# A change to a kernel

A Trainium2 kernel in raw Bass. Each change is traced through the code before it is run; then its result is given, and at the end why.

## The inputs

From the reference program:

~~~python
D_MODEL = 2048
BATCH = 1
SEQ = 256
DEPTH = 2
FFN_HIDDEN = ((8 * D_MODEL + 3 * 256 - 1) // (3 * 256)) * 256
SC_WIDTH = D_MODEL // 2
SC_KERNEL = 3
DN_HEADS = 8
DN_HEAD_DIM = 128
DN_WIDTH = DN_HEADS * DN_HEAD_DIM
DN_CONV = 4
DN_CHUNK = 64
HY_WIDTHS = [SC_WIDTH, SC_WIDTH, SC_WIDTH, 3 * DN_WIDTH, DN_WIDTH, DN_HEADS, DN_HEADS]
HY_COLS = sum(HY_WIDTHS)
NSA_HEADS = 16
NSA_KV_HEADS = 4
NSA_HEAD_DIM = 128
NSA_KV_WIDTH = NSA_KV_HEADS * NSA_HEAD_DIM
CMP_BLOCK = 32
CMP_STRIDE = 16
CMP_HIDDEN = 2 * NSA_HEAD_DIM
SEL_BLOCK = 64
N_SELECT = 16
WINDOW = 512
SEL_Q_BLOCK = 16
WIN_Q_BLOCK = 128
NSA_WIDTHS = [NSA_HEADS * NSA_HEAD_DIM] + [NSA_KV_WIDTH] * 6 + [3 * NSA_HEADS]
NSA_COLS = sum(NSA_WIDTHS)
ATTN_SCALE = NSA_HEAD_DIM ** -0.5
ROPE_THETA = 10000.0
LN_EPS = 1e-5
NORM_EPS = 1e-6
NEG_INF = -1e30
DEEPNORM_ALPHA = (2 * DEPTH) ** 0.25
DEEPNORM_BETA = (8 * DEPTH) ** -0.25
N_EVEN = (DEPTH + 1) // 2
N_ODD = DEPTH // 2
~~~

The reference program's inputs, by name, type and shape:

~~~text
x: float32 [1, 256, 2048]
positions: int32 [1, 256]
ln_mix_g: float32 [2, 2048]
ln_mix_b: float32 [2, 2048]
ln_ffn_g: float32 [2, 2048]
ln_ffn_b: float32 [2, 2048]
ffn_w_in: float32 [2, 2048, 11264]
ffn_w_out: float32 [2, 5632, 2048]
hy_w_in: float32 [1, 2048, 7184]
sc_conv_w: float32 [1, 3, 1024]
dn_conv_w: float32 [1, 4, 3072]
dn_a_log: float32 [1, 8]
dn_dt_bias: float32 [1, 8]
dn_norm_w: float32 [1, 128]
hy_w_out: float32 [1, 2048, 2048]
nsa_w_in: float32 [1, 2048, 5168]
cmp_pos_k: float32 [1, 32, 128]
cmp_w1_k: float32 [1, 4096, 256]
cmp_w2_k: float32 [1, 256, 128]
cmp_pos_v: float32 [1, 32, 128]
cmp_w1_v: float32 [1, 4096, 256]
cmp_w2_v: float32 [1, 256, 128]
nsa_w_out: float32 [1, 2048, 2048]
~~~

## The kernel

This version passes the check below. Parts that the changes do not touch are left out, as marked.

~~~python
from contextlib import ExitStack
import numpy as np
import concourse.bass as bass
from concourse import mybir
F32 = mybir.dt.float32
F32R = mybir.dt.float32r
I32 = mybir.dt.int32
ALU = mybir.AluOpType
ACT = mybir.ActivationFunctionType
AX = mybir.AxisListType
ds = bass.ds
P = 128
D = 2048
KT = D // P
SEQ = 256
NT = SEQ // P
# ... lines 17 to 19 left out
CH = 512
# ... lines 21 to 23 left out
NH, NG = 16, 4
# ... lines 25 to 27 left out
NCMP = SEQ // STRIDE - CMPB // STRIDE + 1
# ... lines 29 to 43 left out
def at(c, i=None, per=0):
    return c if i is None else i * per + c
class Plan:
    def __init__(self):
        self.slab, self.chunk = {}, {}
        s = c = 0
        for name, slabs, chunks in (
            ("qkv", 24, 6), ("ba", 1, 1), ("sc", 24, 6), ("z0", 4, 1), ("z1", 4, 1), ("out0", 16, 0),
            ("ffn0", 88, 22), ("fout0", FT, 0),
            ("vs", 4, 1), ("kc", 4, 1), ("vc", 4, 1), ("gates", 1, 1), ("w1k", 4, 1), ("kvk", 4, 1), ("w1v", 4, 1), ("kv", 8, 2),
            ("q", 16, 4), ("out1", 16, 0),
            ("ffn1", 88, 22), ("fout1", FT, 0),
        ):
            self.slab[name], self.chunk[name] = s, c
            s, c = s + slabs, c + chunks
def trunk(nc, x_in, positions, ln_mix_g, ln_mix_b, ln_ffn_g, ln_ffn_b, ffn_w_in, ffn_w_out,
# ... lines 60 to 63 left out
    S, C = plan.slab, plan.chunk
    ctx = ExitStack()
    with ctx:
        def sem(name):
            return ctx.enter_context(nc.semaphore(name))
        place = [16512]
        def sb(name, shape, dt=F32, offset=None):
            size = 4 * int(np.prod(shape[1:]))
            if offset is None:
                offset = place[0]
                place[0] += (size + 31) // 32 * 32
            return nc.alloc_sbuf_tensor_at(name, shape, dt, offset=offset)
        raw = sb("raw", [P, RAW_SLOTS, 2048])
# ... lines 77 to 84 stand in the diff
        a_hi = sb("a_hi", [P, 4, SEQ], F32R)
        a_lo = sb("a_lo", [P, 4, SEQ], F32R)
        big_at = place[0]
        big = sb("big", [P, 12288])
        yt_at = place[0]
        yt = sb("yt", [P, KT, SEQ])
        gb_at = place[0]
        gb = sb("gb", [P, 2, D])
        ident = sb("ident", [P, P])
        ones = sb("ones", [P, P])
        upper = sb("upper", [P, P])
        neg_lower = sb("neg_lower", [P, P])
        blk_mask = sb("blk_mask", [P, len(BLOCKS), P])
        on_blocks = sb("on_blocks", [P, 4, 2 * BASE])
        low_half = sb("low_half", [P, 6])
        pick_blocks = sb("pick_blocks", [P, NCG])
        pick_gates = sb("pick_gates", [P, 3 * NH])
        lnT = sb("lnT", [P, 2, KT])
        stats = sb("stats", [P, NT, 4, 6])
        mv = sb("mv", [P, NT, 2])
        rstd = sb("rstd", [P, NT])
        nmr = sb("nmr", [P, NT])
        eps_ln = sb("eps_ln", [P, 1])
        eps_nm = sb("eps_nm", [P, 1])
        half_pi = sb("half_pi", [P, 1])
        sm = sb("sm", [P, 16, 16])
        misc_w = sb("misc_w", [P, 136])
        used = 0
        def part(n, shape_str=None, **kw):
            nonlocal used
            v = big[:, used:used + n]
            used += n
            assert used <= 12288
            return v.rearrange(shape_str, **kw) if shape_str else v
        qkvT = part(24 * SEQ, "p (f t) -> p f t", f=24)
# ... lines 120 to 125 left out
        vT_flat = big[:, 16 * SEQ:24 * SEQ]
        gb_flat = gb[:, :, :].rearrange("p a n -> p (a n)")
        dn_more = sb("dn_more", [P, 3, 2048], offset=x_at)
        row_more = sb("row_more", [P, SEQ + P], offset=a_at)
        beta_feature, gc_row = row_more[P - 32:P, 0:SEQ], row_more[0:NT * DNH, SEQ:SEQ + P]
# ... lines 131 to 146 left out
        base_in = sb("base_in", [P, 16, 2 * BASE], offset=a_at + 4 * 512)
        base_out = base_flat[:, 1536:2048].rearrange("p (m c) -> p m c", m=16)
        conv_in = gb_flat[:, 0:2048].rearrange("p (a f t) -> p a f t", a=2, f=4)
        conv_out = gb_flat[:, 2048:3072].rearrange("p (f t) -> p f t", f=4)
        ba_out = yt[:, KT - 1, :]
        norm_sq, norm_q = (gb_flat[:, n:n + 512].rearrange("p (h d) -> p h d", h=4) for n in (3072, 3584))
        hT = big[:, 0:FT * SEQ].rearrange("p (f t) -> p f t", f=FT)
# ... lines 154 to 156 left out
        used = 0
        qT = part(NH * SEQ, "p (h t) -> p h t", h=NH)
        ksT = part(2 * NG * SEQ, "p (b h t) -> p b h t", b=2, h=NG)
        gates_out = ksT[:, 0, 0, :]
        vs = part(2 * NT * 512, "p (b t n) -> p b t n", b=2, t=NT)
        kcT = part(2 * NG * SEQ, "p (b h t) -> p b h t", b=2, h=NG)
# ... lines 163 to 181 left out
        sc_more = sb("sc_more", [P, 2048], offset=a_at)
        sc_buf = [[base[:, 1024 * n:1024 * n + 1024] for n in range(2)] for base in (gb_flat, sc_more)]
        pT_buf = [gb_flat[:, 2048 + 1024 * n:3072 + 1024 * n].rearrange("p (k m) -> p k m", k=2) for n in range(2)]
        kc_flat = kcT.rearrange("p b h t -> p (b h t)")
# ... lines 186 to 188 left out
        gates = sm[:, 8:14, :].rearrange("p a b -> p (a b)").rearrange("p (t n) -> p t n", t=NT)
        blk_at = (gb_at, big_at)
        blk = [sb(f"blk{b}", [P, CMPB, 2 * NCG], F32R, offset=blk_at[b]) for b in range(2)]
        SLOT = 4 * 2048
        spare_at = [big_at + SLOT * k for k in range(6)] + [a_at] + [at_ + SLOT * k for at_ in (yt_at, xt_at, xt_at + 2 * SLOT) for k in range(2)]
        spare_hi = [sb(f"spare_hi{k}", [P, 1024], F32R, offset=v) for k, v in enumerate(spare_at)]
        spare_lo = [sb(f"spare_lo{k}", [P, 1024], F32R, offset=v + SLOT // 2) for k, v in enumerate(spare_at)]
# ... lines 196 to 201 stand in the diff
        half_used = sem("half_used")
        a_hi_ready, a_lo_ready = sem("a_hi_ready"), sem("a_lo_ready")
        pair_free = [sem(f"pair_free{n}") for n in range(2)]
        sp_ready = [sem(f"sp_ready{n}") for n in range(4)]
        sp_free = [sem(f"sp_free{n}") for n in range(4)]
        x_in_sem, xt_in, small_in, nsa_in, w2_in = sem("x_in_sem"), [sem(f"xt_in{q}") for q in range(8)], sem("small_in"), sem("nsa_in"), sem("w2_in")
        gb_in, out_done = sem("gb_in"), sem("out_done")
        consts, pool_chain, x_scaled = sem("consts"), sem("pool_chain"), sem("x_scaled")
        dve, act_done = sem("dve"), sem("act_done")
        var_ready, std_ready, nmr_ready, x_normed = sem("var_ready"), sem("std_ready"), sem("nmr_ready"), sem("x_normed")
        xt_hi_ready, xt_lo_ready = sem("xt_hi_ready"), sem("xt_lo_ready")
        stage_free, silu_done = sem("stage_free"), sem("silu_done")
        hT_ready = sem("hT_ready")
        bank_whole, xT_ready, yt_by_act, yt_by_dve = sem("bank_whole"), sem("xT_ready"), sem("yt_by_act"), sem("yt_by_dve")
        ident_ready, out_ready = sem("ident_ready"), sem("out_ready")
        out_by_pool = sem("out_by_pool")
        base_in_ready = sem("base_in_ready")
        gc_row_ready, gc_out, gc_in, beta_out, beta_in = sem("gc_row_ready"), sem("gc_out"), sem("gc_in"), sem("beta_out"), sem("beta_in")
        for_act, for_pe, from_act, gb_free = sem("for_act"), sem("for_pe"), sem("from_act"), sem("gb_free")
        block = ctx.enter_context(nc.Block())
        def pair(c):
            return bank[2 * (c % 2)], bank[2 * (c % 2) + 1]
# ... lines 224 to 232 left out
        for t, hh in units:
            uses([("kk", t, hh), ("kq", t, hh)])
# ... lines 235 to 269 left out
        N_GATES = 3 * NH
# ... lines 271 to 277 left out
        def wait_sp(eng, name, i=None, per=0):
            eng.wait_ge(sp_ready[K[name] % 4], at(K[name] // 4 + 1, i, per // 4))
# ... lines 280 to 301 left out
        def weights_of(h):
            if h in spared:
                return spare_hi[spared[h]][:, :], spare_lo[spared[h]][:, :]
            return w_hi[:, h % HL_SLOTS, :], w_lo[:, h % HL_SLOTS, :]
# ... lines 306 to 349 left out
        def _(sp):
            def slab(s, src, view, i=None, per=0):
                if s >= RAW_SLOTS:
                    sp.wait_ge(w_lo_ready, at(2 * (s - RAW_SLOTS) + 2, i, 2 * per))
# ... lines 354 to 358 left out
            def small(name, w):
                lo = w.shape[-1] - P
                slab(S[name], w[:, lo:lo + P].rearrange("(k p) n -> p k n", p=P),
                     lambda v: v.rearrange("p (k n) -> p k n", k=KT))
            def chunk(s, w, col, i=None, per=0):
                for quad in range(4):
                    slab(s + quad, cols(w, quad, col), as_in, i, per)
# ... lines 366 to 378 left out
            for p in range(8):
                quad, hf = divmod(p, 2)
# ... lines 381 to 383 left out
                sp.dma_start(as_in(raw[:, quad, :])[:, 2 * hf:2 * hf + 2, :], cols(w, quad, slice(3 * SC, 3 * SC + CH))[:, 2 * hf:2 * hf + 2, :])\
                  .then_inc((slab_in if hf else first_in)[quad], 16)
# ... lines 386 to 430 left out
        def _(pool):
# ... lines 432 to 507 left out
            if stop != "l0":
# ... lines 509 to 518 left out
                pool.tensor_tensor(v, v, gb[:, 1, cols], ALU.add).then_inc(out_by_pool, 1)
# ... lines 520 to 528 left out
        def _(act):
            h_next = [0]
            def halves(count, i=None, per=0):
                for _ in range(count):
# ... lines 533 to 537 left out
                    elif h % 2 == 0:
                        act.wait_ge(slab_in[h // 2 % RAW_SLOTS], at(16 * (h // 2 // RAW_SLOTS + 1), i, 2 * per))
                    if before_in_slot[h] is not None:
                        act.wait_ge(half_used, at(before_in_slot[h] + 1, i, per))
                    if h in all_split:
                        act.wait_ge(a_lo_ready, all_split[h])
                    if h in gates_halves:
                        src = half_of(h).rearrange("p (k n) -> p k n", n=P)[:, :, P - N_GATES:]
                        act.activation(gates_of(h)[:, :, 0:N_GATES], src, ACT.Copy).then_inc(w_hi_ready, 1)
                    else:
                        act.activation(weights_of(h)[0], half_of(h), ACT.Copy).then_inc(w_hi_ready, 1)
# ... lines 549 to 553 left out
            def chunk_in(c, i=None, per=0):
                act.wait_ge(half_used, at(chunk_end[c], i, 16 * per))
                return pair(c)
            def early_split(name, kt):
# ... lines 558 to 561 left out
                act.activation(xt_hi[:, kt, :], outer_src(name)[:, kt, :], ACT.Copy).then_inc(a_hi_ready, 1)
# ... lines 563 to 569 left out
            def outer(name, n):
                src = outer_src(name)
                def split(kt, i=None):
                    act.wait_ge(half_used, at(2 * (S[name] + kt) - 6, i, 8))
                    col = kt if i is None else ds(i * 4 + kt, 1)
                    s_ = src[:, col, :]
                    act.activation(a_hi[:, kt % 4, :], s_, ACT.Copy).then_inc(a_hi_ready, 1)
                def quad(kt, i=None):
# ... lines 578 to 608 left out
            def turned_hi(n, t, q):
# ... lines 610 to 614 left out
                act.activation(xt_hi[:, kts, tok], yt[:, kts, tok], ACT.Copy).then_inc(xt_hi_ready, 1)
# ... lines 616 to 637 left out
            def ffn(layer):
                c0 = C[f"ffn{layer}"]
                def gate(c, n, i=None):
                    b = chunk_in(c, i, 2)
                    if n:
                        act.wait_ge(pair_free[(c - 1) % 2], at((c - 1) // 2 + 1, i, 2))
                    for t in range(NT):
                        ins = act.activation(sg[:, t, :], b[t][:, :], ACT.Silu)
                    ins.then_inc(pair_free[c % 2], 1)
# ... lines 647 to 660 left out
            def last_cols(name, n):
                return sp_bank(name)[:, 0:SEQ].rearrange("p (t m) -> p t m", t=NT)[:, :, P - n:]
            halves(1)
            for p in range(8):
                act.wait_ge(xt_in[p], 16)
                act.activation(xt_hi[:, 2 * p:2 * p + 2, :], yt[:, 2 * p:2 * p + 2, :], ACT.Copy).then_inc(xt_hi_ready, 1)
                if p < 7:
                    halves(1)
            def qkv_turn(k, i=None):
# ... lines 670 to 681 stand in the diff
            act.activation(ba_out, chunk_in(C["ba"])[0][:, 0:SEQ], ACT.Copy).then_inc(pair_free[C["ba"] % 2], 1)
            n_from = [0]
            def done(ins):
                n_from[0] += 1
                ins.then_inc(from_act, 1)
            def square(u):
                act.activation(norm_sq, qkvT[:, 2 * u:2 * u + 2, :].rearrange("p f (a t) -> p (f a) t", a=2),
# ... lines 689 to 697 left out
            for j in range(2):
                for n in range(3):
                    m = 3 * j + n
                    if m == 0:
                        halves(8)
                        wait_sp(act, ("ba",))
                        act.activation(sm[:, 0:NT, :], last_cols(("ba",), 2 * DNH), ACT.Copy).then_inc(sp_free[K[("ba",)] % 4], 1)
# ... lines 705 to 724 left out
                    if n == 0:
                        c = C["sc"] + 3 * j
                        b = chunk_in(c)
                        act.wait_ge(stage_free, 7 + j)
                        for a in range(2):
                            ins = act.activation(conv_in[:, j, 2 * a:2 * a + 2, :],
                                                 b[a][:, :].rearrange("p (f t) -> p f t", f=2), ACT.Copy)
                        ins.then_inc(pair_free[c % 2], 1)
# ... lines 733 to 739 left out
            def put(name, dst, n=512):
                wait_sp(act, name)
                act.activation(dst, sp_bank(name)[:, 0:n].rearrange("p (h d) -> p h d", h=4), ACT.Copy)\
                   .then_inc(sp_free[K[name] % 4], 1)
            def z_out(j):
                c = C["z0"] + j
                b = chunk_in(c)
                for t in range(NT):
                    ins = act.activation(z_tok[:, t, 4 * j:4 * j + 4, :], b[t][:, :].rearrange("p (h d) -> p h d", h=4), ACT.Silu)
                ins.then_inc(pair_free[c % 2], 1)
# ... lines 750 to 773 left out
            for n in range(len(BLOCKS)):
                for t, hh in units:
                    if n == len(BLOCKS) - 1:
                        name = ("g", t, n, hh)
                        wait_sp(act, name)
                        act.activation(tiles_of(t, hh)[5][H:, :, 0:H], in_halves(sp_bank(name))[H:], ACT.Copy)\
# ... lines 780 to 785 left out
                if n < len(BLOCKS) - 1:
                    halves(1)
                    for t, hh in units:
                        name, T = ("tT", t, n, hh), tiles_of(t, hh)[3]
                        if n == len(BLOCKS) - 2:
                            wait_sp(act, name)
                            act.activation(T[0:H, :, 0:H], in_halves(sp_bank(name))[0:H], ACT.Copy).then_inc(sp_free[K[name] % 4], 1)
# ... lines 793 to 826 left out
            late_halves("out0", KT)
# ... lines 828 to 832 left out
            def rotary_tables():
                act.wait_ge(for_act, 23)
                for r, n in ((slice(0, P), slice(0, 2)), (slice(0, NCG), slice(2, 3))):
# ... lines 836 to 839 left out
                    act.activation(sv[:, :, half_n:], angle[r, n, :], ACT.Sin)
                    done(act.activation(cv[:, :, half_n:], turns[r, n, :], ACT.Sin, bias=half_pi[r], scale=-1.0))
            def keep_values(n, c):
                b = chunk_in(c)
                for t in range(NT):
                    ins = act.activation(vs[:, n, t, :], b[t][:, :], ACT.Copy)
                ins.then_inc(pair_free[c % 2], 1)
# ... lines 847 to 856 stand in the diff
            halves(8)
            keys_or_values(1, C["vc"])
            halves(2)
            c = C["gates"]
            act.activation(gates_out[0:2 * N_GATES], chunk_in(c)[0][0:2 * N_GATES, 0:SEQ], ACT.Copy).then_inc(pair_free[c % 2], 1)
            halves(4)
            wait_sp(act, ("gates",))
# ... lines 864 to 869 left out
            def put_sums(c):
                act.activation(cmp_h[0:2 * NCG], chunk_in(c)[0][0:2 * NCG, 0:CMPH], ACT.Copy).then_inc(pair_free[c % 2], 1)
            def rope_stage(c, n_for):
                b = chunk_in(c)
                act.wait_ge(for_act, n_for)
                for t in range(NT):
                    ins = act.activation(rope_in[:, t, :], b[t][:, :], ACT.Copy)
                ins.then_inc(pair_free[c % 2], 1)
# ... lines 878 to 892 left out
            act.activation(vcmp[0:NCMP], sp_bank(name)[0:NCMP, :].rearrange("p (g d) -> p g d", g=NG), ACT.Copy)\
# ... lines 894 to 912 left out
            def compressed_T(g, t):
                name = ("cT", g, t)
                wait_sp(act, name)
                act.activation(pT_cmp[0:NCMP], sp_bank(name)[0:NCMP, :], ACT.Copy).then_inc(sp_free[K[name] % 4], 1)
            def branches_T(g, t):
                for b in range(2):
                    for k in range(t + 1):
                        name = ("pT", g, t, b, k)
                        wait_sp(act, name)
                        act.activation(pT_buf[b][:, k, :], sp_bank(name)[:, :], ACT.Copy).then_inc(sp_free[K[name] % 4], 1)
# ... lines 923 to 967 left out
            late_halves("out1", KT)
# ... lines 969 to 976 left out
        def _(dv):
            h_next = [0]
            n_own, n_pe, n_act = [0], [0], [0]
            def own(ins, i=None, per=0):
                n_own[0] += 1
                ins.then_inc(dve, 1)
                dv.wait_ge(dve, at(n_own[0], i, per))
# ... lines 984 to 994 left out
            def halves(count, i=None, per=0):
                for _ in range(count):
# ... lines 997 to 999 left out
                    hi, lo = weights_of(h)
                    src = half_of(h)
                    if h in gates_halves:
                        src = src.rearrange("p (k n) -> p k n", n=P)[:, :, P - N_GATES:]
                        hi, lo = (gates_of(h)[:, :, n * N_GATES:(n + 1) * N_GATES] for n in range(2))
                    dv.wait_ge(w_hi_ready, at(h + 1, i, per))
                    dv.tensor_tensor(lo, src, hi.bitcast(F32), ALU.subtract).then_inc(w_lo_ready, 1)
# ... lines 1007 to 1009 left out
                with dv.Fori(0, n) as i:
                    body(i)
                assert n_own[0] == o + per_own
                n_own[0] += (n - 1) * per_own
                h_next[0] += (n - 1) * per_halves
            def chunk_in(c, i=None, per=0):
                dv.wait_ge(half_used, at(chunk_end[c], i, 16 * per))
# ... lines 1017 to 1022 stand in the diff
                return ap.unsqueeze(2).to_broadcast([ap.shape[0], ap.shape[1], n])
            def early_split(name, kt):
                dv.wait_ge(a_hi_ready, A0[name] + kt + 1)
                dv.tensor_tensor(xt_lo[:, kt, :], outer_src(name)[:, kt, :], xt_hi[:, kt, :].bitcast(F32), ALU.subtract)\
                  .then_inc(a_lo_ready, 1)
            def late_halves(name, n):
                for kt in range(EARLY[name]):
# ... lines 1030 to 1034 left out
            def outer(name, n, between, turn):
                src = outer_src(name)
                def split(kt, i=None):
                    dv.wait_ge(a_hi_ready, at(A0[name] + kt + 1, i, 4))
                    col = kt if i is None else ds(i * 4 + kt, 1)
# ... lines 1040 to 1042 left out
                def quad(kt, i=None, turn=None):
                    for j in range(4):
                        if kt + j + 2 < n:
                            split(kt + j + 2, i)
                        for k in range(2 if kt + j < n - 2 or i is not None else 0):
# ... lines 1048 to 1054 left out
                quad(0, None, turn)
                loop_over(n // 4 - 3, 8, lambda i: quad(4, i))
                quad(n - 8)
                quad(n - 4)
            def moments(n, t, c):
                if 4 * t + c < 7:
                    dv.wait_ge(bank_whole, 7 * n + 4 * t + c + 1)
                else:
                    dv.wait_ge(half_used, 2 * (S[("out0", "fout0", "out1", "fout1")[n]] + (FT if n % 2 else KT)))
                v = x[:, t, c * CH:(c + 1) * CH]
                own(dv.scalar_tensor_tensor(v, v, ALPHA, acc_bank(n, t, c)[:, :], ALU.mult, ALU.add))
# ... lines 1066 to 1076 left out
            def turned_y(n, t, q):
# ... lines 1078 to 1080 left out
                for a in range(4):
                    kt = 4 * q + a
                    ins = dv.tensor_scalar(yt[:, kt, tok], src[:, a * P:(a + 1) * P], lnT[:, 0, kt:kt + 1], lnT[:, 1, kt:kt + 1],
                                           ALU.mult, ALU.add)
                ins.then_inc(yt_by_dve, 1)
            def turned_lo(n, t, q):
                kts, tok = feature(t, q)
                dv.wait_ge(xt_hi_ready, 8 + turn_no(n, t, q))
                dv.tensor_tensor(xt_lo[:, kts, tok], yt[:, kts, tok], xt_hi[:, kts, tok].bitcast(F32), ALU.subtract)\
                  .then_inc(xt_lo_ready, 1)
# ... lines 1091 to 1128 left out
            def result(t, cols):
                v = x[:, t, cols]
                own(dv.scalar_tensor_tensor(v, v, mv[:, t, 0:1], gb[:, 0, cols], ALU.subtract, ALU.mult))
                dv.scalar_tensor_tensor(v, v, rstd[:, t:t + 1], gb[:, 1, cols], ALU.mult, ALU.add).then_inc(out_ready, 1)
# ... lines 1133 to 1150 left out
            def ffn(layer):
                c0 = C[f"ffn{layer}"]
                def up(n):
                    c = c0 + 2 * n + 1
                    chunk_staged(c - 1)
                    b = chunk_in(c)
# ... lines 1157 to 1160 left out
                    ins.then_inc(pair_free[c % 2], 1)
                def turn(n, k):
                    if k == 0:
                        chunk_staged(c0 + 2 * n + 1)
                    a, c = divmod(k, 4)
                    tok, feat = slice(32 * a, 32 * a + 32), slice(32 * c, 32 * c + 32)
                    src = hid[tok, :, :].rearrange("p t (f n) -> p t f n", f=4)[:, :, :, feat]
                    dst = hT[feat, 4 * n:4 * n + 4, :].rearrange("p f (t m) -> p t f m", t=NT)[:, :, :, tok]
                    ins = dv.transpose(dst, src)
# ... lines 1170 to 1192 left out
            for p in range(8):
                v = slice(2 * p, 2 * p + 2)
                dv.wait_ge(xt_hi_ready, p + 1)
                dv.tensor_tensor(xt_lo[:, v, :], yt[:, v, :], xt_hi[:, v, :].bitcast(F32), ALU.subtract).then_inc(xt_lo_ready, 1)
# ... lines 1197 to 1199 left out
            own(dv.tensor_reduce(low_half[:, 4:5], low_half[:, 0:4], AX.X, ALU.add))
# ... lines 1201 to 1203 left out
            def conv(dst, src, w, taps, i=None, per=0, per_halves=0):
                for tap in range(taps):
                    for f in range(4):
                        wv = w(f, taps - 1 - tap)
                        if tap == 0:
                            ins = dv.tensor_scalar(dst[:, f, :], src[:, f, :], wv, None, ALU.mult)
                        else:
                            ins = dv.scalar_tensor_tensor(dst[:, f, tap:], src[:, f, 0:SEQ - tap], wv, dst[:, f, tap:],
                                                          ALU.mult, ALU.add)
                    if tap < taps - 1:
                        own(ins, i, per)
                    if tap == 1:
                        halves(1, i, per_halves)
                ins.then_inc(stage_free, 1)
            def qkv_turn(k, i=None):
# ... lines 1219 to 1225 stand in the diff
                    f0 = 8 * k + 4 * j
                    conv(qkvT[:, f0:f0 + 4, :] if i is None else qkvT[:, ds(i * 8 + f0, 4), :], conv_in[:, j, :, :], w, DNK, i, 6, 16)
            qkv_turn(0)
            loop_over(2, 16, lambda i: qkv_turn(1, i), per_own=6)
            halves(2)
            s_, abs_, g_ = sm[:, 15, :], sm[:, 8, :], sm[:, 3, :]
            gc_, ngc, egc, nbe, beta, kdec = sm[:, 4, :], sm[:, 5, :], sm[:, 6, :], sm[:, 7, :], sm[:, 2, :], sm[:, 14, 8:16]
# ... lines 1233 to 1246 left out
            for j in range(2):
# ... lines 1248 to 1253 left out
                chunk_staged(c)
                b = chunk_in(c + 1)
                for a in range(2):
                    v = conv_in[:, j, 2 * a:2 * a + 2, :].rearrange("p f t -> p (f t)")
                    ins = dv.tensor_tensor(v, v, b[a][:, :], ALU.mult)
                ins.then_inc(pair_free[(c + 1) % 2], 1)
                dv.wait_ge(pair_free[(c + 1) % 2], (c + 1) // 2 + 1)
                conv(conv_out, conv_in[:, j, :, :], lambda f, tap: misc_w[:, 96 + 3 * (4 * j + f) + tap:97 + 3 * (4 * j + f) + tap], SCK)
                if j == 0:
                    halves_and_units(2, 4)
                else:
                    wait_sp_read(dv, ("ba",))
                    own(dv.tensor_tensor(th(s_), sm[:, 0:2, 8:16], bc(misc_w[:, 128:136], NT), ALU.add))
# ... lines 1267 to 1269 left out
                    own(dv.scalar_tensor_tensor(s_, s_, 0.0, sm[:, 9, :], ALU.max, ALU.add))
# ... lines 1271 to 1283 left out
                b = chunk_in(c + 2)
# ... lines 1285 to 1287 left out
                ins.then_inc(pair_free[(c + 2) % 2], 1)
            dv.wait_ge(gc_in, 16)
            for t, hh in units:
                Dt = tiles_of(t, hh)[0]
                ins = dv.tensor_tensor(Dt, Dt, bc(neg_lower[:, :], 4), ALU.add)
# ... lines 1293 to 1310 left out
            for t, hh in units:
# ... lines 1312 to 1314 left out
                wait_sp(dv, ("kk", t, hh))
                sp_out(dv.tensor_tensor(AT, sp4(("kk", t, hh)), Dt, ALU.mult), ("kk", t, hh))
                wait_sp_read(dv, ("kk", t, hh))
# ... lines 1318 to 1415 left out
            for hh in range(2):
# ... lines 1417 to 1419 left out
                sp_out(dv.tensor_tensor(AT, AT, sp4(name), ALU.add), name)
# ... lines 1421 to 1429 left out
            late_halves("out0", KT)
# ... lines 1431 to 1441 left out
            rows = [(slice(0, P), slice(0, 2)), (slice(0, NCG), slice(2, 3))]
            for r, n in rows:
# ... lines 1444 to 1447 left out
                own(dv.tensor_scalar(tv, av, float(1 / (2 * np.pi)), ROUND, ALU.mult, ALU.add))
                own(dv.tensor_scalar(tv, tv, ROUND, None, ALU.subtract))
                for part_ in (TWO_PI_1, TWO_PI_2, TWO_PI_3):
                    own(dv.scalar_tensor_tensor(av, tv, -part_, av, ALU.mult, ALU.add))
# ... lines 1452 to 1458 left out
            def block_sum(b, hf):
                lo = slice(16 * hf, 16 * hf + 16)
                for g in range(NG):
                    src = kcT[:, b, g, 16 * hf:16 * hf + 16 * NCMP].rearrange("p (n l) -> p l n", l=16)
                    ins = dv.tensor_tensor(blk_sum[:, lo, g * NCMP:(g + 1) * NCMP], src, over(posT[:, b, lo], NCMP), ALU.add)
                own(ins)
            def block_hi(b):
                own(dv.tensor_copy(blk[b][:, :, 0:NCG], blk_sum))
# ... lines 1467 to 1473 stand in the diff
            block_hi(0)
            block_lo(0)
            halves(6)
            dv.wait_ge(from_act, 21)
            n_from[0] = 21
            hd = DH // 2
# ... lines 1480 to 1487 stand in the diff
            block_hi(1)
            halves(1)
            block_lo(1)
            halves(4)
            dv.wait_ge(for_pe, FP[("blocks", 1)])
            name = ("kcmp",)
            wait_sp(dv, name)
            kb = sp_bank(name)
            rows_ = slice(0, NCG)
# ... lines 1497 to 1501 left out
            to_pe(dv.tensor_tensor(ra, ra, rb, ALU.add), ("keys",))
            halves(1)
            def rope(c):
                chunk_staged(c)
# ... lines 1506 to 1514 left out
                dv.tensor_tensor(rope_a, rope_a, rope_b, ALU.add).then_inc(for_pe, 1)
            def put_T(k, dst):
                for a in range(2):
                    dv.wait_ge(sp_ready[(k + a) % 4], (k + a) // 4 + 1)
                    dv.tensor_copy(dst(a), bank[4 + (k + a) % 4][:, :].rearrange("p (h t) -> p h t", h=2)).then_inc(sp_free[(k + a) % 4], 1)
# ... lines 1520 to 1534 left out
            def scores(g, t):
# ... lines 1536 to 1540 left out
                sp_out(dv.scalar_tensor_tensor(sc_cmp[t], v, SCALE, bc(neg_cmp[:, t, :], HPG), ALU.mult, ALU.add), name)
                wait_sp_read(dv, name)
                to_act(dv.tensor_reduce(nmax[:, 0:4], sc_cmp[t], AX.X, ALU.max, negate=True))
                for b in range(2):
                    v = sc_buf[t][b][:, 0:HPG * kn].rearrange("p (h n) -> p h n", h=HPG)
                    hp = HPG // (t + 1)
                    for k in range(t + 1):
                        name = ("s", g, t, b, k)
                        wait_sp(dv, name)
                        mask = neg_upper.rearrange("p a n -> p (a n)")[:, SEQ - kn:SEQ]
                        sp_out(dv.scalar_tensor_tensor(v[:, hp * k:hp * k + hp, :], sp_bank(name)[:, :].rearrange("p (h n) -> p h n", h=hp),
                                                       SCALE, bc(mask, hp), ALU.mult, ALU.add), name)
# ... lines 1553 to 1564 left out
            def branches(g, t):
# ... lines 1566 to 1568 left out
                for b, name in enumerate((("co", g, t), ("po", g, t, 0), ("po", g, t, 1))):
                    wait_sp(dv, name)
                    for h in range(HPG):
# ... lines 1572 to 1574 left out
                        else:
                            ins = dv.scalar_tensor_tensor(o_buf[:, h, :], sp4(name)[:, h, :], w, o_buf[:, h, :], ALU.mult, ALU.add)
# ... lines 1577 to 1624 left out
            late_halves("out1", KT)
# ... lines 1626 to 1629 left out
        def _(pe):
            n_pe = [0]
            def sp_use(name, i=None, per=0):
                k = K[name]
                if k >= 4:
                    pe.wait_ge(sp_free[k % 4], at(k // 4, i, per // 4))
                return bank[4 + k % 4]
            def sp_done(ins, name):
                ins.then_inc(sp_ready[K[name] % 4], 1)
            def handed(name):
                pe.wait_ge(for_pe, FP[name])
            def used(ins, h=None):
                ins.then_inc(half_used, 1)
            def passes(dst, l_hi, l_lo, r_hi, r_lo, start, stop, shared=False):
# ... lines 1644 to 1649 stand in the diff
                for kk in range(2):
                    kt = 4 * quad + 2 * hf + kk
                    cols = slice(kk * CH, (kk + 1) * CH)
                    hi, lo = (w[:, cols] for w in weights_of(h))
                    if by_token:
                        for t in range(NT):
                            v = slice(t * P, (t + 1) * P)
                            ins = passes(b[t][:, :], xt_hi[:, kt, v], xt_lo[:, kt, v], hi, lo, kt == 0, kt == KT - 1)
                    else:
                        for f in range(4):
                            v = slice(f * P, (f + 1) * P)
                            ins = passes(b[f // 2][:, f % 2 * SEQ:(f % 2 + 1) * SEQ], hi[:, v], lo[:, v],
                                         xt_hi[:, kt, :], xt_lo[:, kt, :], kt == 0 and f % 2 == 0, kt == KT - 1, True)
                used(ins)
            def slab_in_chunk(s, quad, b, by_token, i, per, m, after):
                for hf in range(2):
                    if m is not None:
                        pe.wait_ge(xt_lo_ready, 2 * quad + hf + 1)
                    half_in_chunk(s, quad, hf, b, by_token, i, per)
                    if 2 * quad + hf + 1 in (after or {}):
                        after[2 * quad + hf + 1]()
            def chunk(s, c, by_token, i=None, per=0, between=None, m=None, after=None):
                if c >= 2:
                    pe.wait_ge(pair_free[c % 2], at(c // 2, i, per // 2))
                b = pair(c)
                if between:
                    after = {2: between}
                for quad in range(4):
                    slab_in_chunk(s, quad, b, by_token, i, 4 * per, m, after)
            def small(s, c):
                if c >= 2:
                    pe.wait_ge(pair_free[c % 2], c // 2)
                b = pair(c)[0]
                for hf in range(2):
                    h = 2 * s + hf
                    pe.wait_ge(w_lo_ready, h + 1)
                    for kk in range(KT // 2):
                        kt = hf * (KT // 2) + kk
                        cols = slice(kk * P, (kk + 1) * P)
                        ins = passes(b[:, 0:SEQ], w_hi[:, h % HL_SLOTS, cols], w_lo[:, h % HL_SLOTS, cols],
                                     xt_hi[:, kt, :], xt_lo[:, kt, :], kt == 0, kt == KT - 1)
                    used(ins)
            def both_parts(b, n, stacked, m, r_hi, r_lo, start, stop):
                def hi():
                    return pe.matmul(b[0:2 * m, 0:n], stacked[:, 0:2 * m], r_hi, start=start, stop=stop)
                def lo():
                    return pe.matmul(b[0:m, 0:n], stacked[:, 0:m], r_lo, start=False, stop=False)
                if stop:
                    lo()
                    return hi()
                hi()
                return lo()
            def stacked_gates():
                c = C["gates"]
                pe.wait_ge(pair_free[c % 2], c // 2)
                b = pair(c)[0]
                for hf, h in enumerate(gates_halves):
                    pe.wait_ge(w_lo_ready, h + 1)
                    for kk in range(KT // 2):
                        kt, w = hf * (KT // 2) + kk, gates_of(h)[:, kk, :]
                        ins = both_parts(b, SEQ, w, N_GATES, xt_hi[:, kt, :], xt_lo[:, kt, :], kt == 0, kt == KT - 1)
                    used(ins)
            def gates_T():
                c, name = C["gates"], ("gates",)
                pe.wait_ge(pair_free[c % 2], c // 2 + 1)
# ... lines 1715 to 1720 left out
            def small_T(name, c, src):
                pe.wait_ge(pair_free[c % 2], c // 2 + 1)
# ... lines 1723 to 1726 left out
            def outer(name, n):
# ... lines 1728 to 1730 left out
                for hf, t in ((0, 0), (1, 0), (1, 1), (0, 1)):
                    h = 2 * S[name] + hf
                    pe.wait_ge(w_lo_ready, h + 1)
                    if hf == 0:
                        pe.wait_ge(pair_free[(c + t) % 2], (c + t - 2) // 2 + 1)
# ... lines 1736 to 1751 left out
            def outer_tile(name, norm, kt, tokens, i=None):
                pe.wait_ge(a_lo_ready, at(A0[name] + kt + 1, i, 4))
                hi, lo = act_tile(name, kt)
                for hf in range(2):
                    h = 2 * (S[name] + kt) + hf
                    pe.wait_ge(w_lo_ready, at(h + 1, i, 8))
                    for cc in range(2):
                        for t in tokens:
                            v = slice(t * P, (t + 1) * P)
                            w = [part_[:, cc * CH:(cc + 1) * CH] for part_ in weights_of(h)]
                            ins = passes(acc_bank(norm, t, 2 * hf + cc)[:, :], hi[:, v], lo[:, v], *w, False, False)
                    if tokens[-1] == NT - 1:
                        used(ins)
            def outer_tail(name, norm, n):
                h0 = 2 * (S[name] + n - 2)
                for t in range(NT):
                    v = slice(t * P, (t + 1) * P)
                    outer_tile(name, norm, n - TAIL, [t])
                    for c in range(4):
                        hf, cols = c // 2, slice(c % 2 * CH, (c % 2 + 1) * CH)
                        for k in range(2):
                            kt, h = n - 2 + k, h0 + 2 * k + hf
                            hi, lo = act_tile(name, kt)
                            pe.wait_ge(w_lo_ready, h + 1)
                            pe.wait_ge(a_lo_ready, A0[name] + kt + 1)
                            w = [part_[:, cols] for part_ in weights_of(h)]
                            ins = passes(acc_bank(norm, t, c)[:, :], hi[:, v], lo[:, v], *w, False, k == 1)
# ... lines 1779 to 1799 left out
            def head(n):
                s, b = S[HEAD[n]], pair(C[HEAD[n]])
                def tokens_of(t, quad):
                    pe.wait_ge(xt_lo_ready, 8 + turn_no(n, t, quad))
                    for hf in range(2):
                        h = 2 * (s + quad) + hf
                        pe.wait_ge(w_lo_ready, h + 1)
                        for kk in range(2):
                            kt, v = 4 * quad + 2 * hf + kk, slice(t * P, (t + 1) * P)
                            w = [part_[:, kk * CH:(kk + 1) * CH] for part_ in weights_of(h)]
                            ins = passes(b[t][:, :], xt_hi[:, kt, v], xt_lo[:, kt, v], *w, kt == 0, kt == KT - 1)
                        if t:
                            used(ins)
                        elif hf == 0 and quad >= 2:
                            x_tile_T(n, 1, 2 * quad - 4)
                            x_tile_T(n, 1, 2 * quad - 3)
                x_tile_T(n, 0, 3)
                for t in range(NT):
                    for quad in range(4):
                        tokens_of(t, quad)
            def ffn(layer):
                s0, c0 = S[f"ffn{layer}"], C[f"ffn{layer}"]
                head(2 * layer)
                chunk(s0 + 4, c0 + 1, True)
                with pe.Fori(0, 5) as i:
                    for n in range(2):
                        chunk(s0 + 8 + 8 * n, c0 + 2 + 2 * n, True, i, 4)
# ... lines 1827 to 1838 stand in the diff
                name = ("norm", u)
                b = sp_use(name)
                sp_done(pe.matmul(b[:, :], ones[:, :], norm_sq.rearrange("p h d -> p (h d)"), start=True, stop=True), name)
            def decays():
                handed(("g",))
                b = sp_use(("gc",))
                pe.matmul(b[:, 0:16], upper[:, :], sm[:, 3, :], start=True, stop=True)
                pe.matmul(b[0:NT * DNH, P:2 * P], sm[:, 3, :], upper[:, :], start=True, stop=True)
                sp_done(pe.matmul(b[:, 16:24], ones[:, :], sm[:, 3, 0:8], start=True, stop=True), ("gc",))
            for n in range(6):
# ... lines 1849 to 1854 left out
                chunk(S["sc"] + 4 * n, C["sc"] + n, False, after=after)
            pe.wait_ge(for_act, 8)
            pe.wait_ge(silu_done, 6)
            def transposes(name, srcs, rows=P):
                b = sp_use(name)
                for h, src in enumerate(srcs):
# ... lines 1861 to 1863 left out
            def z_halves(count):
                for _ in range(count):
                    j, m = divmod(n_z[0], 8)
                    c = C["z0"] + j
                    if m == 0:
                        pe.wait_ge(pair_free[c % 2], c // 2)
                    half_in_chunk(S["z0"] + 4 * j, m // 2, m % 2, pair(c), True)
# ... lines 1871 to 1890 left out
            for t, hh in units:
                v = slice(t * P, (t + 1) * P)
                by_head(("kk", t, hh), lambda h: qkvT[:, 8 + 4 * hh + h, v], lambda h: qkvT[:, 8 + 4 * hh + h, v])
# ... lines 1894 to 1938 left out
            def out_halves(count, norm=0, name="out0"):
                for _ in range(count):
# ... lines 1941 to 1943 left out
                    pe.wait_ge(w_lo_ready, h + 1)
                    on_small = name == "out0" and col == 1 and kt == 0
                    for t, cc in ((1, 0), (1, 1), (0, 0), (0, 1)) if on_small else ((0, 0), (1, 0), (0, 1), (1, 1)):
# ... lines 1947 to 1949 left out
                        w = [part_[:, cc * CH:(cc + 1) * CH] for part_ in weights_of(h)]
                        v = slice(t * P, (t + 1) * P)
                        ins = passes(acc_bank(norm, t, 2 * col + cc)[:, :], xt_hi[:, kt, v], xt_lo[:, kt, v], *w, kt == 0, False)
                    used(ins)
# ... lines 1954 to 1970 left out
            for c in (C["z0"], C["z1"]):
                pe.wait_ge(pair_free[c % 2], c // 2 + 1)
# ... lines 1973 to 1978 left out
            for hh in range(2):
                v = slice(P, 2 * P)
# ... lines 1981 to 1989 left out
            turned_out(0)
            out_halves(2)
            turned_out(1)
            assert [K[("y", t, hh)] % 4 for t in range(NT) for hh in range(2)] == [2, 3, 0, 1]
            out_halves(EARLY["out0"])
            late_outer("out0", KT, 0)
            ffn(0)
# ... lines 1997 to 2004 stand in the diff
                b = sp_use(name)
                for k in range(2):
                    ins = pe.matmul(b[:, 64 * k:64 * k + NCG], cmp_h[0:2 * NCG, k * P:(k + 1) * P], pick_blocks[0:2 * NCG, :],
                                    start=True, stop=True)
                sp_done(ins, name)
            def keys_cmp():
                name = ("kcmp",)
# ... lines 2012 to 2031 left out
            def compress(b_, after):
                s, c = (S["w1k"], C["w1k"]) if b_ == 0 else (S["w1v"], C["w1v"])
                pe.wait_ge(pair_free[c % 2], c // 2)
                b = pair(c)[0]
                handed(("blocks", b_))
                for q in range(8):
                    h = 2 * s + q
                    pe.wait_ge(w_lo_ready, h + 1)
                    for ll in range(4):
                        l = 4 * q + ll
                        cols = slice(ll * CMPH, (ll + 1) * CMPH)
                        ins = both_parts(b, CMPH, blk[b_][:, l, :], NCG, w_hi[:, h % HL_SLOTS, cols], w_lo[:, h % HL_SLOTS, cols],
                                         l == 0, l == CMPB - 1)
                    used(ins)
                    if q + 1 in after:
                        after[q + 1]()
            def heads_T(names):
                for a, name in enumerate(names):
                    b = sp_use(name)
                    for h in range(2):
                        for t in range(NT):
                            ins = pe.transpose(b[:, h * SEQ + t * P:h * SEQ + (t + 1) * P],
# ... lines 2054 to 2059 left out
            chunk(S["kvk"], C["kvk"], True, after={2: lambda: hidden_T(("kh",), C["w1k"]), 5: keys_cmp})
            compress(1, {3: keys_cmp_T})
            chunk(S["kv"], C["kv"], True, after={2: lambda: hidden_T(("vh",), C["w1v"]), 4: lambda: turned(0), 6: values_cmp})
            chunk(S["kv"] + 4, C["kv"] + 1, True, after={2: lambda: turned(1)})
            chunk(S["q"], C["q"], True)
            def scores(g, t):
                v = slice(t * P, (t + 1) * P)
# ... lines 2067 to 2116 left out
            def fill(count):
                for _ in range(count):
                    if n_q[0] < 8 * NG:
                        j, m = divmod(n_q[0], 8)
                        c = C["q"] + j
                        if m == 0:
                            pe.wait_ge(pair_free[c % 2], c // 2)
                        half_in_chunk(S["q"] + 4 * j, m // 2, m % 2, pair(c), True)
                        n_q[0] += 1
                    else:
                        if n_out[0] == 0:
                            for c in (C["q"] + NG - 2, C["q"] + NG - 1):
                                pe.wait_ge(pair_free[c % 2], c // 2 + 1)
# ... lines 2130 to 2196 left out
~~~

## The check

Each version is built for the chip and then run in the instruction-level simulator with its race detector on. The run must end, and the outputs must be finite and agree with the reference within bounds. A version can fail by a data race, a semaphore race, a deadlock, NaN or inf, wrong values, a read of memory that it has not written, or a refusal by the build. The simulator fills memory that was never written with NaN and refuses most reads of bytes that still belong to an earlier tile. The race detector takes semaphore waits and drains, with what follows from them, as order. Queue order serves between TensorE's matmuls and transposes, except in the row-tile case below; on another engine it does not order a compute instruction's write after an earlier compute instruction's read, whatever the distance. It also counts as data races, when nothing orders them, two engines on one PSUM bank and 32-partition quadrant, reads included; two matmuls from different row tiles of one tiling mode into one bank and quadrant; and two Pool instructions in which different Q7 cores both read or both write the same 16 partitions, the cores being counted from each operand's start partition. A wait on an engine's compute instruction covers its earlier compute instructions. Most reads of SBUF or PSUM bytes last written under another tensor's name are refused, padding included.

## Change 1, to the kernel above

~~~diff
--- before.py
+++ after.py
@@ -77,8 +77,8 @@
         w_hi = sb("w_hi", [P, HL_SLOTS, 1024], F32R)
         w_lo = sb("w_lo", [P, HL_SLOTS, 1024], F32R)
         xt_at = place[0]
-        xt_hi = sb("xt_hi", [P, KT, SEQ], F32R)
-        xt_lo = sb("xt_lo", [P, KT, SEQ], F32R)
+        xt_both = sb("xt_both", [P, 2, KT, SEQ], F32R)
+        xt_hi, xt_lo = xt_both[:, 0, :, :], xt_both[:, 1, :, :]
         x_at = place[0]
         x = sb("x", [P, NT, D])
         a_at = place[0]
@@ -196,6 +196,9 @@
         bank = [ctx.enter_context(nc.psum_tensor(f"bank{n}", [P, 512], F32)) for n in range(8)]
         def pair(c):
             return bank[2 * (c % 2)], bank[2 * (c % 2) + 1]
+        def wide(c):
+            return *pair(c), bank[4 + 2 * (c % 2)], bank[5 + 2 * (c % 2)]
+        halves_staged = sem("halves_staged")
         slab_in = [sem(f"slab_in{n}") for n in range(RAW_SLOTS)]
         first_in = [sem(f"first_in{n}") for n in range(RAW_SLOTS)]
         w_hi_ready, w_lo_ready = sem("w_hi_ready"), sem("w_lo_ready")
@@ -670,12 +673,12 @@
                 for j in range(2):
                     halves(LEAD if k + j == 0 else 8, i, 16)
                     c = C["qkv"] + 2 * k + j
-                    b = chunk_in(c, i, 1)
+                    chunk_in(c, i, 1)
+                    b = wide(c)
                     act.wait_ge(stage_free, at(2 * k + j + 1, i, 2))
-                    for n in range(2):
-                        ins = act.activation(conv_in[:, j, 2 * n:2 * n + 2, :],
-                                             b[n][:, :].rearrange("p (f t) -> p f t", f=2), ACT.Copy)
-                    ins.then_inc(pair_free[c % 2], 1)
+                    for f in range(4):
+                        ins = act.activation(conv_in[:, j, f, :], b[f][:, 0:SEQ], ACT.Copy)
+                    ins.then_inc(halves_staged, 1)
             qkv_turn(0)
             loop_over(2, 16, lambda i: qkv_turn(1, i))
             halves(2)
@@ -847,10 +850,10 @@
             halves(3)
             keep_values(0, C["vs"])
             def keys_or_values(n, c):
-                b = chunk_in(c)
-                for a in range(2):
-                    ins = act.activation(kcT[:, n, 2 * a:2 * a + 2, :], b[a][:, :].rearrange("p (f t) -> p f t", f=2), ACT.Copy)
-                ins.then_inc(pair_free[c % 2], 1)
+                chunk_in(c)
+                for f, b in enumerate(wide(c)):
+                    ins = act.activation(kcT[:, n, f, :], b[:, 0:SEQ], ACT.Copy)
+                ins.then_inc(halves_staged, 1)
             halves(8)
             keys_or_values(0, C["kc"])
             rotary_tables()
@@ -1017,6 +1020,12 @@
                 return pair(c)
             def chunk_staged(c, i=None, per=0):
                 dv.wait_ge(pair_free[c % 2], at(c // 2 + 1, i, per))
+            def chunk_joined(c, n, dst, i=None, per=0):
+                dv.wait_ge(halves_staged, at(n, i, 2 * per))
+                for f, b in enumerate(wide(c)):
+                    ins = dv.tensor_tensor(dst(f), dst(f), b[:, SEQ:], ALU.add)
+                ins.then_inc(pair_free[c % 2], 1)
+                chunk_staged(c, i, per)
             def bc(ap, n):
                 return ap.unsqueeze(1).to_broadcast([ap.shape[0], n, ap.shape[-1]])
             def over(ap, n):
@@ -1219,7 +1228,7 @@
                 for j in range(2):
                     if k + j:
                         halves(7, i, 16)
-                    chunk_staged(C["qkv"] + 2 * k + j, i, 1)
+                    chunk_joined(C["qkv"] + 2 * k + j, 2 * k + j + 1, lambda f: conv_in[:, j, f, :], i, 1)
                     def w(f, tap):
                         n = 32 * k + 16 * j + 4 * f + tap
                         return misc_w[:, n:n + 1] if i is None else misc_w[:, ds(i * 32 + n, 1)]
@@ -1467,7 +1476,7 @@
             def block_lo(b):
                 to_pe(dv.tensor_tensor(blk[b][:, :, NCG:], blk_sum, blk[b][:, :, 0:NCG].bitcast(F32), ALU.subtract), ("blocks", b))
             dv.wait_ge(x_scaled, 2 * NT)
-            chunk_staged(C["kc"])
+            chunk_joined(C["kc"], 7, lambda f: kcT[:, 0, f, :])
             for hf in range(2):
                 block_sum(0, hf)
             halves(2)
@@ -1480,8 +1489,8 @@
             for cv, sv in ((cosb, sinb), (cosc[0:NCG].unsqueeze(1), sinc[0:NCG].unsqueeze(1))):
                 own(dv.tensor_copy(cv[:, :, 0:hd], cv[:, :, hd:]))
                 own(dv.tensor_scalar(sv[:, :, 0:hd], sv[:, :, hd:], -1.0, None, ALU.mult))
+            chunk_joined(C["vc"], 8, lambda f: kcT[:, 1, f, :])
             halves(9)
-            chunk_staged(C["vc"])
             for hf in range(2):
                 block_sum(1, hf)
                 halves(2 - hf)
@@ -1644,6 +1653,25 @@
                 pe.matmul(dst, l_hi, r_hi, start=start, stop=False, skip_group_check=shared)
                 pe.matmul(dst, l_hi, r_lo, start=False, stop=False, skip_group_check=shared)
                 return pe.matmul(dst, l_lo, r_hi, start=False, stop=stop, skip_group_check=shared)
+            def half_in_wide(s, quad, hf, b, i=None, per=0):
+                h = 2 * (s + quad) + hf
+                pe.wait_ge(w_lo_ready, at(h + 1, i, 2 * per))
+                hi, lo = weights_of(h)
+                for kk in range(2):
+                    kt = 4 * quad + 2 * hf + kk
+                    for f in range(4):
+                        v = slice(kk * CH + f * P, kk * CH + (f + 1) * P)
+                        pe.matmul(b[f][:, :], hi[:, v], xt_both[:, :, kt, :], start=kt == 0, stop=False, skip_group_check=True)
+                        ins = pe.matmul(b[f][:, 0:SEQ], lo[:, v], xt_hi[:, kt, :], start=False, stop=kt == KT - 1, skip_group_check=True)
+                used(ins)
+            def wide_chunk(s, c, i=None, per=0, m=None):
+                if c >= 2:
+                    pe.wait_ge(pair_free[c % 2], at(c // 2, i, per // 2))
+                for quad in range(4):
+                    for hf in range(2):
+                        if m is not None:
+                            pe.wait_ge(xt_lo_ready, 2 * quad + hf + 1)
+                        half_in_wide(s, quad, hf, wide(c), i, 4 * per)
             def half_in_chunk(s, quad, hf, b, by_token, i=None, per=0):
                 h = 2 * (s + quad) + hf
                 pe.wait_ge(w_lo_ready, at(h + 1, i, 2 * per))
@@ -1827,12 +1855,12 @@
                         chunk(s0 + 12 + 8 * n, c0 + 3 + 2 * n, True, i, 4)
                 outer(f"fout{layer}", FT)
             chunks_before = {"out0": C["ffn0"], "fout0": C["vs"], "out1": C["ffn1"], "fout1": C["fout1"]}
-            chunk(S["qkv"], C["qkv"], False, m=0)
+            wide_chunk(S["qkv"], C["qkv"], m=0)
             pe.wait_ge(ident_ready, 1)
-            chunk(S["qkv"] + 4, C["qkv"] + 1, False)
+            wide_chunk(S["qkv"] + 4, C["qkv"] + 1)
             with pe.Fori(0, 2) as i:
                 for j in range(2):
-                    chunk(S["qkv"] + 8 + 4 * j, C["qkv"] + 2 + j, False, i, 2)
+                    wide_chunk(S["qkv"] + 8 + 4 * j, C["qkv"] + 2 + j, i, 2)
             small(S["ba"], C["ba"])
             def squares_sum(u):
                 pe.wait_ge(act_done, u + 1)
@@ -1997,8 +2025,8 @@
             if stop == "l0":
                 return
             head(1)
-            chunk(S["kc"], C["kc"], False)
-            chunk(S["vc"], C["vc"], False)
+            wide_chunk(S["kc"], C["kc"])
+            wide_chunk(S["vc"], C["vc"])
             stacked_gates()
             def hidden_T(name, c):
                 pe.wait_ge(pair_free[c % 2], c // 2 + 1)
~~~

### Trace

**1. The hunks, in order.**
- `xt_both` [P,2,KT,SEQ] replaces the two tensors `xt_hi` and `xt_lo`, which become views of it.
- `wide(c)` gives banks 0,1,4,5 for even c and 2,3,6,7 for odd c. `halves_staged` is a new semaphore.
- ACT `qkv_turn` copies columns 0:SEQ of four banks into `conv_in` and increments `halves_staged` instead of `pair_free`.
- ACT `keys_or_values` does the same into `kcT[:, n, f, :]`.
- DVE `chunk_joined` waits `halves_staged`, adds columns SEQ: of each bank, increments `pair_free`, then waits on it.
- DVE `qkv_turn`, kc and vc call it. The vc call now stands before `halves(9)`.
- PE gains `half_in_wide` and `wide_chunk`, used for the six qkv chunks, kc and vc.

**2. Layout.** Each old tensor took 16·256·4 = 16384 bytes per partition, a multiple of 32. `xt_both` takes 32768, so `x_at` does not move. Writers go through views of `xt_both`, and the new reads use that same name.

**3. Arithmetic.** For block f the wide matmul streams `xt_both[:, :, kt, :]`, 2·256 = 512 columns, into one whole bank. Columns 0:256 collect hi·xt_hi and columns 256:512 collect hi·xt_lo. The second matmul adds lo·xt_hi to columns 0:256. The joined sum holds the same three products as `passes`. Slices `kk*CH + f*P` match the old `cols` plus `v`. For kt = 15, quad 3, hf 1, kk 1, the weight columns are 512 to 1023, inside the 1024.

**4. Written-bits.** At kt = 0 `start=True` falls on the full-bank matmul. The Trainium skill's PSUM page says this clears the bits over the bank and quadrants and overwrites. The lo matmul follows with `start=False` and accumulates. Each f has its own bank, so no group clears another. Columns 256:512 never see `stop=True`. The same page says `last_mm` has no observable effect, and the call carries `skip_group_check=True`. How the builder treats the open half is not printed.

**5. Operand rules.** The output is 512 fp32, exactly one bank. The moving operand takes partitions from dim 0, and later dims step inside the partition. The DVE add has one PSUM input and one SBUF input, fp32. The output has shape [P,512] against a moving [P,2,256]; the element counts agree, and no printed line shows a stricter shape test.

**6. Does DVE meet ACT on a bank?** ACT's fourth copy carries `ins.then_inc(halves_staged, 1)`, which covers the three earlier ones. DVE waits first. Values: c=0 waits 1, c=1 waits 2; in the loop i=0 waits 3 and 4, and i=1 waits 5 and 6. ACT makes six increments in that order, then kc gives 7 and vc gives 8. They agree.

**7. Does the PE overwrite an unread bank?** `wide_chunk` for c=2 waits `pair_free[0]` ≥ 1, now incremented after the last DVE add of c=0. For c=4 (i=1, j=0) the value is at(1, 1, 1) = 2; c=5 likewise waits `pair_free[1]` ≥ 2. ACT's reads precede through `halves_staged`.

**8. DVE read after its own write.** `conv` reads `conv_in` after `chunk_staged(c, i, per)`: c=2 waits 2, c=4 waits 3, each meeting the join's own increment. DVE's write over its older conv reads is ordered through `stage_free`, ACT's wait on it, and `halves_staged`. `kcT` also is read after that wait.

**9. Can a small product hit banks 4 to 7 early?** `sp_use` has no wait for k < 4. After qkv, `small(ba)` is c=6 and waits `pair_free[0]` ≥ 3, the freeing of chunk 4 (banks 4,5). The first sc chunk is c=7 and waits `pair_free[1]` ≥ 3, the freeing of chunk 5 (banks 6,7). The printed call passes the hooks as `after=after`, run behind that wait. Lines 1849 to 1854 are left out, so which hooks run is not seen, but hooks passed this way are safe.

**10. Banks at kc and vc.** The chunk sum is qkv 0-5, ba 6, sc 7-12, z 13-14, ffn0 15-36, vs 37, kc 38, vc 39, gates 40, w1k 41. kc writes banks 4,5 and vc 6,7. Their last users are the fout0 accumulators and the x transposes. `tokens_of` waits `xt_lo_ready` for every (t, quad), which follows the reads of the turned tiles, and those follow the moments. The PE passes all of them before kc.

**11. After vc.** `stacked_gates` waits `pair_free[0]` ≥ 20, which is kc's join. `compress(0)` at c=41 waits `pair_free[1]` ≥ 20, which is vc's join (39//2+1). Small products in compress's hooks stand behind both. Where `gates_T` is called is left out.

**12. Mixed incrementers of `pair_free`.** ACT's increment for ba can come only after `small`, which waited for DVE's third. ACT's gates increment likewise follows kc's join. No threshold can be met by the wrong one.

**13. Does moving the vc join before `halves(9)` deadlock?** The join needs the PE to finish vc, so DVE must already have split vc's eight halves. At the kc join DVE has already split through kc's end, or the old wait there would have hung. Between the joins stand `halves(2)` and `halves(6)`, which is 8. That reaches vc's end. ACT too does 8 between kc and vc, so its lead over DVE, bounded by raw-slot reuse through `w_lo_ready`, is what it was at kc. Rotary tables and `from_act` 21 come before the join on both sides. No cycle shows.

**14. Does the later `pair_free` in qkv make a cycle?** PE chunk c+2 needs join(c), which needs ACT's copy of c and DVE's earlier halves. ACT's next eight halves need slots released by chunks up to about c+1, unless LEAD exceeded the slot count. LEAD is not printed. The DVE position is the same as the old `chunk_staged`, which waited for the same ACT work.

**15. First chunk.** With m=0 the PE waits `xt_lo_ready` ≥ 2·quad+hf+1, where value p+1 covers kt 2p and 2p+1. For quad 0, hf 1 it waits 2 and reads kt 2,3. ACT may then be writing `xt_hi` at higher kt. Those bytes are disjoint from the strided read, though they lie between its two rows, so only a bounding-range detector would object.

**16. Weighing.** No fault is certain. The riskiest new access is the use of banks 4 to 7 next to the small products. The `pair_free` waits of `small`, `chunk`, `stacked_gates` and `compress` close it. What remains is the builder's view of the 3-D moving operand, the missing stop, and the hidden hooks. The forecast is a pass.

Verdict before the run: it passes the check (chance of passing: 77 in 100).

### Result

The version passed the check. It also gave the right result on a Trainium2 chip.

## Why change 1 passed

A near version read memory that it had not written, or went out of bounds:

~~~text
RuntimeError: Attempt to read data for sbuf tensor xt_both_54 (id: 11) accessed memory that's potentially conflicting with
  - xt_hi_52 (line 75, 
~~~

From that version to this one:

~~~diff
--- before.py
+++ after.py
@@ -78,7 +78,6 @@
         w_lo = sb("w_lo", [P, HL_SLOTS, 1024], F32R)
         xt_at = place[0]
-        xt_hi = sb("xt_hi", [P, KT, SEQ], F32R)
-        xt_lo = sb("xt_lo", [P, KT, SEQ], F32R)
-        xt_both = sb("xt_both", [P, 2, KT, SEQ], F32R, offset=xt_at)
+        xt_both = sb("xt_both", [P, 2, KT, SEQ], F32R)
+        xt_hi, xt_lo = xt_both[:, 0, :, :], xt_both[:, 1, :, :]
         x_at = place[0]
         x = sb("x", [P, NT, D])
@@ -1491,6 +1490,6 @@
                 own(dv.tensor_copy(cv[:, :, 0:hd], cv[:, :, hd:]))
                 own(dv.tensor_scalar(sv[:, :, 0:hd], sv[:, :, hd:], -1.0, None, ALU.mult))
+            chunk_joined(C["vc"], 8, lambda f: kcT[:, 1, f, :])
             halves(9)
-            chunk_joined(C["vc"], 8, lambda f: kcT[:, 1, f, :])
             for hf in range(2):
                 block_sum(1, hf)
~~~

The change makes one matmul stream both operand halves: `xt_both[:, :, kt, :]`. The bytes it reads are written by ACT and DVE through the names `xt_hi` and `xt_lo`. The lines that keep this right are `xt_both = sb("xt_both", [P, 2, KT, SEQ], F32R)` and `xt_hi, xt_lo = xt_both[:, 0, :, :], xt_both[:, 1, :, :]`. They make one tensor of 32768 bytes per partition, so what is written through `xt_hi` and `xt_lo` is written under the name that the matmul reads.

The near version kept `xt_hi` and `xt_lo` as tensors of their own and laid `xt_both` over them with `offset=xt_at`. The bytes were the same, but they were last written under other names. Its message says so: a read of `xt_both_54` is "potentially conflicting with" `xt_hi_52`. The deciding rule is stated by the check: most reads of SBUF or PSUM bytes last written under another tensor's name are refused. It is a rule of the checker. No run of the near version on a chip is shown. The two versions also differ in the place of vc's `chunk_joined`, which stood after `halves(9)` in the near version; the message does not concern that line, and no run isolates it.

In PSUM the sum also holds. The full-bank matmul starts each bank at `kt == 0`, and the `lo` matmul then adds to columns 0 to 255. That follows the skill's rule that a starting matmul clears the written-bits and overwrites.

The trace in hindsight. The forecast was right. Step 2 decided it: "Writers go through views of `xt_both`, and the new reads use that same name." It closed the point exactly where the near version failed, though step 16 ranked banks 4 to 7 as the riskier access. Recounted and right: `halves_staged` 1 to 8; kc as chunk 38, vc as 39 and their joins both at 20; 16384 bytes for each old tensor.

Step 10 rested on left-out lines for the last users of the banks; steps 9 and 11 left hooks and `gates_T` unseen, and step 14 lacked `LEAD`. The pass settles these for the simulator, and also the 3-D moving operand, the missing stop on columns 256 to 511, and the bounding-range doubt of step 15. The chip run shows a right result.

To carry over. When a change reads two neighbouring buffers through one wider tensor, check that the writers address those bytes through views of that same tensor; this checker allows a second allocation laid at the same offset, but refuses most reads through it of bytes last written under the other name.
